# A change to a kernel

A Trainium2 kernel in Tile. Each change is traced through the code before it is run; then its result is given, and at the end why.

## The inputs

From the reference program:

~~~python
D_MODEL = 2048
BATCH = 1
SEQ = 512
DEPTH = 2
DEC_BATCH = 1
DEC_SEQ = 64
PAST_LEN = 128
CHUNK = 64
N_MIXERS = 2
N_A_LAYERS = (DEPTH + 1) // 2
N_B_LAYERS = DEPTH // 2
EPS = 1e-6
NEG_INF = -1e30
A_HEADS = 16
A_HEAD_DIM = D_MODEL // A_HEADS
A_WIDTH = A_HEADS * A_HEAD_DIM
A_LEFT_CHUNKS = 8
A_WINDOW = A_LEFT_CHUNKS * CHUNK
A_BAND = A_WINDOW + CHUNK
REL_CLIP = 128
A_SCALE = A_HEAD_DIM ** -0.5
B_HEADS = 16
B_NOPE = 128
B_ROPE = 64
B_V = 128
B_QK = B_NOPE + B_ROPE
B_Q_RANK = D_MODEL // 4
B_KV_RANK = 512
B_WIDTH = B_HEADS * B_V
B_IN = B_Q_RANK + B_KV_RANK + B_ROPE + B_WIDTH
B_SCALE = B_QK ** -0.5
ROPE_THETA = 10000.0
Q_BLOCK = 128
kernel_name = 'hybrid_chunkband_mla_streaming_step'
_drawn_inputs = setup_inputs
def setup_inputs(seed: int = 0) -> dict:
    key = jax.random.key(seed)
    ks = jax.random.split(key, 26)
    f32 = jnp.float32
    def nrm(k, shape, scale):
        return jax.random.normal(k, shape, f32) * scale
    def gain(k, shape):
        return 1.0 + 0.01 * jax.random.normal(k, shape, f32)
    a_cache = min(A_WINDOW, PAST_LEN)
    na, nb = N_A_LAYERS, N_B_LAYERS
    return {
        'x_prompt': nrm(ks[0], (BATCH, SEQ, D_MODEL), 1.0),
        'x_sample': nrm(ks[1], (DEC_BATCH, DEC_SEQ, D_MODEL), 1.0),
        'cache_a_k': nrm(ks[2], (na, DEC_BATCH, a_cache, A_HEADS, A_HEAD_DIM), 1.0),
        'cache_a_v': nrm(ks[3], (na, DEC_BATCH, a_cache, A_HEADS, A_HEAD_DIM), 1.0),
        'cache_b_ckv': nrm(ks[4], (nb, DEC_BATCH, PAST_LEN, B_KV_RANK), 1.0),
        'cache_b_krope': nrm(ks[5], (nb, DEC_BATCH, PAST_LEN, B_ROPE), 1.0),
        'a_ln': gain(ks[6], (na, D_MODEL)),
        'w_a_in': nrm(ks[7], (na, D_MODEL, 4 * A_WIDTH), D_MODEL ** -0.5),
        'a_q_norm': gain(ks[8], (na, A_HEAD_DIM)),
        'a_k_norm': gain(ks[9], (na, A_HEAD_DIM)),
        'a_rel_bias': nrm(ks[10], (na, A_HEADS, 2 * REL_CLIP + 1), 0.2),
        'w_a_out': nrm(ks[11], (na, A_WIDTH, D_MODEL), A_WIDTH ** -0.5),
        'b_ln': gain(ks[12], (nb, D_MODEL)),
        'w_b_in': nrm(ks[13], (nb, D_MODEL, B_IN), D_MODEL ** -0.5),
        'b_q_a_norm': gain(ks[14], (nb, B_Q_RANK)),
        'w_b_uq': nrm(ks[15], (nb, B_Q_RANK, B_HEADS * B_QK), B_Q_RANK ** -0.5),
        'b_kv_a_norm': gain(ks[16], (nb, B_KV_RANK)),
        'w_b_uk': nrm(ks[17], (nb, B_KV_RANK, B_HEADS * B_NOPE), B_KV_RANK ** -0.5),
        'w_b_uv': nrm(ks[18], (nb, B_KV_RANK, B_HEADS * B_V), B_KV_RANK ** -0.5),
        'b_q_nope_norm': gain(ks[19], (nb, B_NOPE)),
        'b_k_nope_norm': gain(ks[20], (nb, B_NOPE)),
        'b_q_rope_norm': gain(ks[21], (nb, B_ROPE)),
        'b_k_rope_norm': gain(ks[22], (nb, B_ROPE)),
        'w_b_out': nrm(ks[23], (nb, B_WIDTH, D_MODEL), B_WIDTH ** -0.5),
    }
def setup_inputs(seed=0):
    import zlib
    import numpy as np
    out = dict(_drawn_inputs(seed))
    spreads = {}
    factors = {'a_ln': 5.536,
     'a_q_norm': 8.0,
     'a_k_norm': 5.043,
     'a_rel_bias': 4.244,
     'b_ln': 5.72,
     'b_q_a_norm': 8.0,
     'b_kv_a_norm': 5.603,
     'b_q_nope_norm': 8.0,
     'b_k_nope_norm': 8.0,
     'b_q_rope_norm': 8.0,
     'b_k_rope_norm': 6.953,
     'cache_a_k': 8.0,
     'cache_a_v': 8.0}
    for name, (base, spread) in spreads.items():
        noise = np.random.default_rng([zlib.crc32(name.encode()), seed]).standard_normal(out[name].shape)
        drawn = base * np.exp(spread * noise) if base else spread * noise
        out[name] = __import__('jax').numpy.asarray(drawn.astype(out[name].dtype))
    for name, factor in factors.items():
        out[name] = (out[name] * factor).astype(out[name].dtype)
    return out
~~~

## The kernel

This version passes the check below. Parts that the changes do not touch are left out, as marked.

~~~python
import numpy as np
import concourse.bass as bass
import concourse.tile as tile
from concourse import mybir
F32 = mybir.dt.float32
F32R = mybir.dt.float32r
AF = mybir.ActivationFunctionType
ALU = mybir.AluOpType
P = 128
D = 2048
KT = 16
NS = 64
NP = 512
N = NS + NP
NC = 128
NK = NC + N
PK = NC + NS
H = 16
EPS = 1e-6
BIG = 1e30
HUGE = 3e38
A_SCALE = 128 ** -0.5
B_SCALE = 192 ** -0.5
WH = 512
G_LNA, G_LNB, G_CQ, G_CKV, G_AQ, G_AK, G_QN, G_KN, G_QR, G_KR = 0, 16, 32, 36, 40, 41, 42, 43, 44, 45
N_G = 46
class Order:
    def __init__(self, slots):
        self.now = 0.0
        self.free = {t: [0.0] * n for t, n in slots.items()}
        self.streams = []
        self.count = 0
    def spawn(self, rank, gen):
        self.streams.append([rank, self.count, gen, 0.0])
        self.count += 1
        self.streams.sort(key=lambda s: s[:2])
    def ready_at(self, w):
        if w is None:
            return 0.0
        if isinstance(w, str):
            return min(self.free[w])
        if callable(w):
            return 0.0 if w() else None
        return w
    def run(self):
        while self.streams:
            at = [(self.ready_at(s[3]), s) for s in self.streams]
            at = [(t, s) for t, s in at if t is not None]
            assert at, "streams wait for each other"
            go = next((s for t, s in at if t <= self.now), None)
            if go is None:
                self.now = min(t for t, _ in at)
                continue
            try:
                go[3] = next(go[2])
            except StopIteration:
                self.streams.remove(go)
    def take(self, tag):
        f = self.free[tag]
        f[f.index(min(f))] = float("inf")
    def give(self, tag, after):
        f = self.free[tag]
        f[f.index(float("inf"))] = self.now + after
class Weights:
    def __init__(self, load, parts, ahead):
        self.load, self.parts, self.ahead = load, list(parts), ahead
        self.next, self.got = 0, []
    def prefetch(self, n):
        while len(self.got) < n and self.next < len(self.parts):
            self.got.append(self.load(*self.parts[self.next]))
            self.next += 1
    def get(self, ahead=None):
        self.prefetch((self.ahead if ahead is None else ahead) + 1)
        return self.got.pop(0)
def build(tc, xT, wa_in, wa_out, wb_in, wuq, wuk, wuqr, wuv, wb_out, kcT, vc, ckvcT, krcT, gains, rtab,
          ident, cosT, sinT, yT, kT, vT, ckvT, krT):
    nc = tc.nc
    nc.scalar.preload_act_table_set("natural_log_exp_and_others")
    with tc.manual_schedule(engines={mybir.EngineType.PE}):
        encoder(tc, xT, wa_in, wa_out, wb_in, wuq, wuk, wuqr, wuv, wb_out, kcT, vc, ckvcT, krcT, gains, rtab,
                ident, cosT, sinT, yT, kT, vT, ckvT, krT)
def encoder(tc, xT, wa_in, wa_out, wb_in, wuq, wuk, wuqr, wuv, wb_out, kcT, vc, ckvcT, krcT, gains, rtab,
            ident, cosT, sinT, yT, kT, vT, ckvT, krT):
    nc = tc.nc
    ACT = nc.scalar
    V = nc.vector
    od_ = Order({"mm": 2, "st": 1, "x": 2})
    def pool(name, bufs=1, side="left", space=None):
        kw = dict(name=name, bufs=bufs)
        if space is None:
            kw["side"] = side
            kw["reuse_waits"] = "tile"
        else:
            kw["space"] = space
        g = tc.tile_pool(**kw)
        return g, g.__enter__()
    def close(g):
        g.__exit__(None, None, None)
    g_d, dram = pool("dram", space=bass.MemoryType.DRAM)
    g_p, psum = pool("psum", space=bass.MemoryType.PSUM)
    g_c, cp = pool("const")
    g_w, wp = pool("weights")
    x1d = dram.tile([D, N], F32, name="x1d")
    od = dram.tile([D, N], F32, name="od")
    qrd = dram.tile([D, N], F32, name="qrd")
    qd = dram.tile([D, N], F32, name="qd")
    def ps_of(tag, name):
        od_.take(tag)
        if tag == "x":
            return psum.tile([P, 512], F32, tag="x", bufs=2, name=name)
        return psum.tile([P, 2, 512], F32, tag=tag, bufs=2 if tag == "mm" else 1, name=name)
    def two(ap):
        return ap.rearrange("p (c n) -> p c n", c=2)
    def matmul(out, lhs, rhs, start, stop, **kw):
        n = rhs.shape[-1]
        if rhs.dtype == F32R:
            od_.now += (n / 2.4 + 3) / 1e3 if n >= 256 else 0.213
        else:
            od_.now += 4 * (n / 2.4 + 2) / 1e3
        nc.tensor.matmul(out, lhs, rhs, start=start, stop=stop, **kw)
    def transpose(out, in_):
        od_.now += 0.109 * in_.shape[-1] / P
        nc.tensor.transpose(out=out, in_=in_, identity=idt)
    idt = cp.tile([P, P], F32, name="idt")
    gn = cp.tile([P, N_G], F32, name="gn")
    nc.gpsimd.dma_start(gn, gains)
    nc.gpsimd.dma_start(idt, ident)
    ones = cp.tile([P, P], F32R, name="ones")
    V.memset(ones.bitcast(F32), 1.0)
    blk = cp.tile([P, P], F32R, name="blk")
    V.memset(blk.bitcast(F32), 0.0)
    V.memset(blk[0:64, 0:64].bitcast(F32), 1.0)
    V.memset(blk[64:128, 64:128].bitcast(F32), 1.0)
    gs = cp.tile([P, 8], F32, name="gs")
    epst = cp.tile([P, 1], F32, name="epst")
    V.memset(epst, EPS)
    onet = cp.tile([P, 1], F32, name="onet")
    V.memset(onet, 1.0)
    def gain(col, to, factor):
        V.tensor_scalar_mul(gs[:, to:to + 1], gn[:, col:col + 1], factor)
        return gs[:, to:to + 1]
    gaq = gain(G_AQ, 0, A_SCALE / 256)
    gak = gain(G_AK, 1, -1.0 / 256)
    gqn = gain(G_QN, 2, B_SCALE / 256)
    gkn = gain(G_KN, 3, -1.0 / 256)
    gqr = gain(G_QR, 4, B_SCALE / 128)
    gkr = gain(G_KR, 5, -1.0 / 128)
    gkva = cp.tile([P, 4], F32, name="gkva")
    V.tensor_scalar_mul(gkva, gn[:, G_CKV:G_CKV + 4], -1.0 / 1024)
    gcq = cp.tile([P, 4], F32, name="gcq")
    V.tensor_scalar_mul(gcq, gn[:, G_CQ:G_CQ + 4], -1.0 / 1024)
    def split(src, hi, lo):
        ACT.copy(hi, src)
        V.tensor_tensor(out=lo, in0=src, in1=hi.bitcast(F32), op=ALU.subtract)
    def split_g(src, col, hi, lo):
        ACT.activation(hi, src, AF.Identity, scale=col)
        V.scalar_tensor_tensor(out=lo, in0=src, scalar=col, in1=hi.bitcast(F32),
                               op0=ALU.mult, op1=ALU.subtract)
    def wload(src, name):
        raw = wp.tile([P, WH], F32, tag="wraw", bufs=WRAW, name=name + "r")
        hi = wp.tile([P, WH], F32R, tag="whi", bufs=WHL, name=name + "h")
        lo = wp.tile([P, WH], F32R, tag="wlo", bufs=WHL, name=name + "l")
        nc.sync.dma_start(raw if len(src.shape) == 2 else raw.rearrange("p (w n) -> p w n", w=src.shape[1]), src)
        split(raw, hi, lo)
        return hi, lo
    def parts_of(w2d, tiles, name, n=4):
        for m in tiles:
            for part in range(n):
                yield w2d[m * P:(m + 1) * P, part * WH:(part + 1) * WH], f"{name}{m}_{part}"
    def mm3(out, lhs, rhs, first, last):
        for j, (a, b) in enumerate(((0, 0), (0, 1), (1, 0))):
            for c in range(len(out)):
                matmul(out[c], lhs[a], rhs[c][b], start=first and j == 0, stop=last and j == 2)
    def proj(ps, ws, xs, width, nkt=KT):
        hh = width // 2
        for kt in range(nkt):
            if kt % 4 == 0:
                hi, lo = ws.get()
            s = slice(kt % 4 * P, kt % 4 * P + P)
            mm3([ps[:, c, :hh] for c in range(2)], (hi[:, s], lo[:, s]),
                [[x[:, c * hh:(c + 1) * hh] for x in xs[kt]] for c in range(2)], kt == 0, kt == nkt - 1)
            yield None
    def two_first(parts):
        parts = list(parts)
        return [parts[j // 2 + j % 2 * 4] for j in range(8)] + parts[8:]
    def both(pss, name, ws, xs, before):
        for m in range(2):
            yield "mm"
            pss.append(ps_of("mm", f"{name}{m}"))
        gens = [proj(ps, ws, xs, N) for ps in pss]
        for kt in range(KT):
            yield from before(kt)
            for g in gens[:1] if kt >= KT - 2 else gens:
                next(g)
                yield None
        yield from gens[1]
    def beside(gen, other, n):
        for j, w in enumerate(gen):
            yield w
            if j % n == 0:
                next(other, None)
    def block_operands(o, o2, pool, name):
        L, R = slice(0, 288), slice(288, 576)
        X = {1: [], 2: [], 3: [], 4: [], 5: [], 6: [], 7: []}
        for j in range(8):
            X[1].append([x[:, L] for x in o2[j]])
            X[2].append([x[:, L] for x in o2[j + 8]])
            X[3].append([x[:, R] for x in o2[j + 8]])
        def put(p, j, src):
            if p == 4:
                hi, lo = [x[:, R] for x in o2[j]]
            else:
                hi = pool.tile([P, 288], F32R, tag="T", bufs=48, name=f"{name}T{p}h{j}")
                lo = pool.tile([P, 288], F32R, tag="T", bufs=48, name=f"{name}T{p}l{j}")
            split(src, hi, lo)
            X[p].append((hi, lo))
        def less(out, a, b):
            V.tensor_tensor(out=out, in0=a, in1=b, op=ALU.subtract)
        def neither(out, a, b):
            V.scalar_tensor_tensor(out=out, in0=a, scalar=-1.0, in1=b, op0=ALU.mult, op1=ALU.subtract)
        def form():
            for j in range(8):
                a, b = o(j)
                less(a[:, L], a[:, L], a[:, R])
                put(5, j, a[:, L])
                less(a[:, R], b[:, R], a[:, R])
                put(7, j, a[:, R])
                neither(b[:, R], b[:, R], a[:, L])
                put(6, j, b[:, R])
                neither(b[:, L], b[:, L], b[:, R])
                late.append(b[:, L])
                yield None
        def last():
            for j in range(8):
                put(4, j, late[j])
        late = []
        return X, form(), last
    SEQ = 5, 1, 2, 6, 4, 7, 3
    def block_weights(w2d, pairs, raw_tile, sum_tile, name):
        def loads():
            for m1, m2 in pairs:
                S = {}
                def block(i, k, c):
                    m, part = (m1, m2)[i - 1], 2 * k - 2 + c
                    return w2d[m * P:(m + 1) * P, part * WH:(part + 1) * WH]
                def add(t, src):
                    nc.gpsimd.dma_start(t, src, accum_op=ALU.add)
                for p in SEQ:
                    for c in range(2):
                        n_ = f"{name}{m1}p{p}{c}"
                        if p == 5:
                            t = S[c] = sum_tile(n_)
                        elif p in (6, 3):
                            t = S[c]
                        else:
                            t = raw_tile(n_)
                        if p in (1, 7):
                            nc.sync.dma_start(t, block(1, 1, c))
                        elif p == 2:
                            nc.sync.dma_start(t, block(1, 2, c))
                        elif p == 4:
                            nc.sync.dma_start(t, block(2, 2, c))
                        elif p == 5:
                            nc.sync.dma_start(t, block(2, 1, c))
                        if p == 5:
                            add(t, block(2, 2, c))
                        elif p == 6:
                            add(t, block(1, 1, c))
                        elif p == 3:
                            add(t, block(1, 2, c))
                        elif p == 7:
                            add(t, block(2, 1, c))
                        yield t, n_
        raws = Ahead(loads(), LOADS)
        for _ in range(14 * len(pairs)):
            src, n_ = raws.get()
            hi = wp.tile([P, WH], F32R, tag="whi", bufs=WHL, name=n_ + "h")
            lo = wp.tile([P, WH], F32R, tag="wlo", bufs=WHL, name=n_ + "l")
            split(src, hi, lo)
            yield hi, lo
    class Ahead:
        def __init__(self, gen, n):
            self.gen, self.n, self.got = gen, n, []
        def fill(self, n):
            while len(self.got) < n:
                x = next(self.gen, None)
                if x is None:
                    break
                self.got.append(x)
        def get(self):
            self.fill(self.n + 1)
            return self.got.pop(0)
    def block_pairs(w2d, X, pairs, raw_tile, sum_tile, residual, out_tile, done, name):
        L, R = slice(0, 288), slice(288, 576)
        ws = Ahead(block_weights(w2d, pairs, raw_tile, sum_tile, name), WHL - 2)
        for m1, m2 in pairs:
            n_ = f"{name}{m1}"
            x1, x2 = residual(m1), residual(m2)
            y1, y2 = out_tile(m1), out_tile(m2)
            for p in SEQ:
                if p == 1:
                    yield "mm"
                    a = ps_of("mm", n_ + "a")[:, 0, :288]
                elif p in (5, 2, 4):
                    yield "x"
                    b = ps_of("x", f"{n_}p{p}")[:, :288]
                if p == 5:
                    c5 = b
                ps = a if p in (1, 6, 7) else c5 if p in (5, 3) else b
                for c in range(2):
                    hi, lo = ws.get()
                    for j in range(4):
                        s = slice(j * P, (j + 1) * P)
                        xh, xl = X[p][4 * c + j]
                        ends = c == 1 and j == 3
                        begins = p not in (6, 7, 3) and c == 0 and j == 0
                        matmul(ps, hi[:, s], xh, begins, False, skip_group_check=True)
                        matmul(ps, hi[:, s], xl, False, False, skip_group_check=True)
                        matmul(ps, lo[:, s], xh, False, ends, skip_group_check=True)
                        yield None
                with tc.high_priority():
                    if p == 7:
                        V.tensor_tensor(out=two(y2), in0=two(y2), in1=ps[:, None, :].to_broadcast((P, 2, 288)),
                                        op=ALU.subtract)
                    else:
                        y, h_, add, op = {5: (y2, R, x2, ALU.subtract), 1: (y1, L, x1, ALU.add),
                                          2: (y1, L, y1, ALU.add), 6: (y1, R, x1, ALU.add),
                                          4: (y2, L, x2, ALU.subtract), 3: (y1, R, y1, ALU.add)}[p]
                        V.tensor_tensor(out=y[:, h_], in0=add[:, h_], in1=ps, op=op)
                if p == 7:
                    od_.give("mm", L_M)
                elif p in (2, 4, 3):
                    od_.give("x", L_M)
            done(m1, y1)
            done(m2, y2)
    def square_sum(acc, src, tp, w, first, name):
        if first:
            ACT.activation(acc, src, AF.Square)
            return
        sq = tp("s1", F32, name + "sq")[:, :w]
        ACT.activation(sq, src, AF.Square)
        V.tensor_tensor(out=acc, in0=acc, in1=sq, op=ALU.add)
    def col_sums(sq, tp, w, ones_ap, name, wait=2.0):
        s2 = tp("s2", F32R, name + "s2")[:, :w]
        s3 = tp("s3", F32R, name + "s3")[:, :w]
        split(sq, s2, s3)
        h = w // 2
        yield od_.now + wait
        yield "st"
        st = ps_of("st", name + "st")
        for j, s in enumerate((s2, s3)):
            for c in range(2):
                matmul(st[:, c, :h], ones_ap, s[:, c * h:(c + 1) * h], start=j == 0, stop=j == 1)
        return st, sq, s2
# ... lines 355 to 370 left out
    def squares(src, tp, w, ones_ap, name):
        sq = tp("s1", F32, name + "sq")[:, :w]
        ACT.activation(sq, src, AF.Square)
        return (yield from col_sums(sq, tp, w, ones_ap, name, L_SQ))
    def rnorm(sums, n, w, base=None, coef=None, keep=None):
# ... lines 376 to 379 left out
        if plain:
            ACT.activation(two(t), ms, AF.Ln, scale=1.0 / n, bias=epst[:, 0:1])
        else:
            if base is None:
                V.tensor_scalar_add(two(keep), ms, n * EPS)
                ms = two(keep)
            else:
                V.scalar_tensor_tensor(out=ms, in0=two(base), scalar=coef, in1=ms, op0=ALU.mult, op1=ALU.add)
            ACT.activation(two(t), ms, AF.Ln, scale=1.0 / n)
        ACT.activation(y, t, AF.Exp, scale=-0.5)
        y = y.bitcast(F32)
        ACT.activation(t, y, AF.Square)
        V.scalar_tensor_tensor(out=two(t), in0=ms, scalar=n * EPS if plain else 0.0, in1=two(t),
                               op0=ALU.add, op1=ALU.mult)
        od_.give("st", L_ST)
        V.scalar_tensor_tensor(out=t, in0=t, scalar=3.0 * n, in1=y, op0=ALU.subtract, op1=ALU.mult)
        return t
    def scaled(raw, col, z):
        V.scalar_tensor_tensor(out=raw, in0=raw, scalar=col, in1=z, op0=ALU.mult, op1=ALU.mult)
    def raw_of(ps, tp, w, name):
        raw = tp("raw", F32, name)[:, :w]
        ACT.copy(two(raw), ps[:, :, :w // 2])
        od_.give("mm", L_M)
        return raw
    def gate(ps, rs, dst, tp, name):
        V.tensor_tensor(out=two(dst), in0=ps, in1=two(rs), op=ALU.mult)
        u = tp("s1", F32, name + "u")[:, :N]
        ACT.activation(u, dst, AF.Abs)
        ACT.activation(u, u, AF.Exp, scale=-1.0)
        ACT.activation(u, u, AF.Ln, bias=onet[:, 0:1])
        V.scalar_tensor_tensor(out=u, in0=dst, scalar=0.0, in1=u, op0=ALU.min, op1=ALU.subtract)
        ACT.activation(u, u, AF.Exp)
        V.tensor_tensor(out=dst, in0=dst, in1=u, op=ALU.mult)
    def softmax(s_ps, w, nb, pp, name):
        pr = pp.tile([P, 512], F32, tag="P", bufs=2, name=name + "P")[:, :w]
        sm = pp.tile([P, 4], F32, tag="sm", bufs=4, name=name + "sm")
        V.tensor_tensor_reduce(out=pr, in0=s_ps, in1=nb, op0=ALU.add, op1=ALU.min, scale=1.0,
                               scalar=HUGE, accum_out=sm[:, 0:1])
        od_.give("x", L_X)
        ACT.activation(pr, pr, AF.Exp, bias=sm[:, 0:1], scale=-1.0, accum_out=sm[:, 1:2])
        V.reciprocal(sm[:, 2:3], sm[:, 1:2])
        V.tensor_scalar_mul(pr, pr, sm[:, 2:3])
        return pr
    def attention(score, scored, tailing, nb, nbs, pt, late, pp, name):
        pr, done = {}, {}
        def s_tile(i):
            yield "x"
            s = ps_of("x", f"{name}s{i}")
            if i < 0:
                score(s[:, :256], 0, 0, 256)
                with tc.high_priority():
                    pr[i] = softmax(s[:, :PK], PK, nbs, pp, name + "s")
            else:
                w = (i + 1) * P
                score(s[:, :max(w, 256)], NS + i * P, PK, max(w, 256))
# ... lines 435 to 437 left out
        def t_tile(i):
# ... lines 439 to 441 left out
            if i < 0:
                transpose(tps[:, :P], pr[i][:, :P])
                transpose(tps[:NS, P:2 * P], pr[i][:, P:PK])
                pts = pp.tile([P, 2 * NS], F32, tag="pts", bufs=1, name=name + "pts")
# ... lines 446 to 448 left out
                pr[i] = pts
            else:
                for kt in range(i + 1):
                    transpose(tps[:, kt * P:(kt + 1) * P], pr[i][:, kt * P:(kt + 1) * P])
# ... lines 453 to 458 left out
        def o_tile(i):
# ... lines 460 to 465 left out
            if i < 0:
                matmul(o[:, :NS], vcache, pr[i][:, :NS], start=True, stop=False)
                matmul(o[:, :NS], vnew, pr[i][:NS, NS:], start=False, stop=True)
                c, n = 0, NS
            else:
                for kt in range(4):
                    q0 = min(kt, 2)
# ... lines 473 to 489 left out
    def make_pt(pp):
        pt = []
        for x in "hl":
            t = pp.tile([P, 13, P], F32R, name="pt" + x)
            V.memset(t[:, 11, :].bitcast(F32), 0.0)
            pt.append(t)
        return pt
    g_t1, t1 = pool("t1")
    g_o, op_ = pool("oa")
    g_at, ap_ = pool("atta", side="right")
    def tpa(tag, dt, name):
        return ap_.tile([P, N], dt, tag=tag, bufs={"acc": 1, "s1": S1A, "s2": S2A, "s3": S3A, "raw": 3}.get(tag, 2), name=name)
# ... lines 502 to 506 left out
    def load_x(kt):
        x = op_.tile([P, N], F32, tag="o", bufs=16, name=f"x{kt}")
        xs.append(x)
        nc.sync.dma_start(x, xT[kt * P:(kt + 1) * P, :])
        hi = t1.tile([P, N], F32R, tag="hl", bufs=32, name=f"hh{kt}")
        lo = t1.tile([P, N], F32R, tag="hl", bufs=32, name=f"hl{kt}")
        split_g(x, gn[:, G_LNA + kt:G_LNA + kt + 1], hi, lo)
        h.append((hi, lo))
# ... lines 515 to 517 left out
    EX = ap_.tile([P, N], F32, name="EX")
    rs = ap_.tile([P, N], F32, name="rs")
    ptA = make_pt(ap_)
    nbA = []
    for i in range(2):
        t = ap_.tile([P, 512], F32, name=f"nbA{i}")
# ... lines 524 to 527 left out
    def stats_a(acc):
        st = yield from col_sums(acc, tpa, N, ones, "lna", L_LN)
        z = rnorm(st, D, N, keep=EX)
        V.tensor_scalar_mul(rs, z, -0.5 / D)
        state["ln"] = od_.now + L_RS
    def head_a(hd):
        n_ = f"a{hd}"
        got = {}
        def qk_chain(which, ps):
            col = gak if which else gaq
            raw = raw_of(ps, tpa, N, f"{n_}raw{which}")
            if which:
                kc = ap_.tile([P, NC], F32, tag="kc", bufs=2, name=n_ + "kc")
# ... lines 541 to 547 left out
            if which == 0:
                hi = ap_.tile([P, N], F32R, tag="qh", bufs=1, name=n_ + "qh")
                lo = ap_.tile([P, N], F32R, tag="ql", bufs=1, name=n_ + "ql")
                split(raw, hi, lo)
            else:
                nc.gpsimd.dma_start(kT[hd * P:(hd + 1) * P, :], raw)
                hi = ap_.tile([P, NK], F32R, tag="kh", bufs=1, name=n_ + "kh")
                lo = ap_.tile([P, NK], F32R, tag="kl", bufs=1, name=n_ + "kl")
# ... lines 556 to 559 left out
        def v_chain(pss, tag):
# ... lines 561 to 568 left out
            vs = ap_.tile([P, 2, P], F32, tag="vs", bufs=2, name=n_ + "vs")
# ... lines 570 to 580 left out
            vh = ap_.tile([P, 512], F32R, tag="vh", bufs=1, name=n_ + "vh")
            vl = ap_.tile([P, 512], F32R, tag="vl", bufs=1, name=n_ + "vl")
# ... lines 583 to 585 left out
        def g_chain(ps):
            sg = op_.tile([P, N], F32, tag="o", bufs=16, name=n_ + "sg")
            if hd == 0:
                ACT.copy(two(sg), ps)
                od_.give("st", L_M)
                ps = two(sg)
            yield lambda: state["ln"]
            gate(ps, rs, sg, tpa, n_)
            if hd > 0:
                od_.give("mm", L_M)
            got["g"] = sg, max(od_.now, state["ln"]) + L_G
        def bias():
            T = ap_.tile([P, 256], F32, tag="T", bufs=2, name=n_ + "T")
            nc.sync.dma_start(T, rtab[hd * P:(hd + 1) * P, :])
            nb = nbA[hd % 2]
            nbs = ap_.tile([P, PK], F32, tag="nbs", bufs=1, name=n_ + "nbs")
            V.tensor_scalar(out=nb[:, 256:], in0=T, scalar1=T[:, 0:1], scalar2=-1.0,
                            op0=ALU.subtract, op1=ALU.mult)
            V.tensor_copy(nbs, nb[:, 256:256 + PK])
            V.memset(nb[0:64, 448:], BIG)
            return nb, nbs
        def attend():
            yield lambda: 0 in got and 1 in got
            (qh, ql), (kh, kl) = got[0], got[1]
            nb, nbs = bias()
            def score(out, q0, k0, n):
                mm3([out], (qh[:, q0:q0 + P], ql[:, q0:q0 + P]), [(kh[:, k0:k0 + n], kl[:, k0:k0 + n])],
                    True, True)
            def scored():
                state["scored"] = hd
            def late():
                if "v" not in got or "g" not in got:
                    return None
                vh, vl, vs = got["v"]
                return ([lambda kt, t=t: t[:, kt * P:(kt + 1) * P] for t in (vh, vl)],
                        vs[:, 0, :], vs[:NS, 1, :], got["g"])
            yield from attention(score, scored, lambda: None, nb, nbs, ptA, late, ap_, n_)
            oA[hd] = got["g"][0]
        od_.spawn(0, attend())
        if hd == 0:
            pq, pk, pg = (ps_of(tag, f"{n_}p{x}") for tag, x in (("mm", "q"), ("mm", "k"), ("st", "g")))
            pv = [ps_of("x", f"{n_}pv{c}") for c in range(2)]
            outs = [[p[:, c, :288] for c in range(2)] for p in (pq, pk)] + [[p[:, :288] for p in pv]]
            outs.append([pg[:, c, :288] for c in range(2)])
            acc = tpa("acc", F32, "lna_acc")
            for kt in range(KT):
                hi, lo = ws.get(3)
                for w in range(4):
                    s = slice(w * P, (w + 1) * P)
                    mm3(outs[w], (hi[:, s], lo[:, s]), [[x[:, c * 288:(c + 1) * 288] for x in h[kt]] for c in range(2)],
                        kt == 0, kt == KT - 1)
                yield None
                if kt + 4 < KT:
                    load_x(kt + 4)
                square_sum(acc, xs[kt], tpa, N, kt == 0, f"lna{kt}")
            od_.spawn(1, qk_chain(0, pq))
            od_.spawn(1, qk_chain(1, pk))
            od_.spawn(1, v_chain([p[:, None, :288] for p in pv], "x"))
            od_.spawn(1, g_chain(pg[:, :, :288]))
            od_.spawn(1, stats_a(acc))
            return
        for which in range(4):
            yield "mm"
            ps = ps_of("mm", f"{n_}p{which}")
            yield from proj(ps, ws, h, N)
            if which < 2:
                od_.spawn(1, qk_chain(which, ps))
            elif which == 2:
                od_.spawn(1, v_chain([ps[:, :, :288]], "mm"))
            else:
                od_.spawn(1, g_chain(ps[:, :, :288]))
    oA = [None] * H
    def layer_a():
        for hd in range(H):
            yield from head_a(hd)
        state["in"] = True
    def heads_a(kt):
        for j in range(kt, min(kt + 3, H)):
            if o2[j] is None:
                if j > kt and oA[j] is None:
                    break
                yield lambda: oA[j] is not None
                hi = t1.tile([P, N], F32R, tag="hl", bufs=32, name=f"oh{j}")
                lo = t1.tile([P, N], F32R, tag="hl", bufs=32, name=f"ol{j}")
                split(oA[j], hi, lo)
                o2[j] = hi, lo
    wo = Weights(wload, two_first(parts_of(wa_out, range(4), "wao")), 3)
    first = []
    def out_first_a():
        yield lambda: state["in"]
        yield from both(first, "ao", wo, o2, heads_a)
    od_.spawn(5, layer_a())
    od_.spawn(6, out_first_a())
    od_.run()
    close(g_at)
    g_T, Tp = pool("blocksa", side="right")
    X, form_a, last_a = block_operands(lambda j: (oA[j], oA[j + 8]), o2, Tp, "ao")
    g_ao, aop = pool("aout", side="right")
    def tpo(tag, dt, name):
        return aop.tile([P, N], dt, tag=tag, bufs=1 if tag in ("s1", "acc") else 2, name=name)
    acc = tpo("acc", F32, "lnb_acc")
    def raw_a(name):
        return op_.tile([P, WH], F32, tag="o", bufs=16, name=name)
    def residual_a(m):
        xr = tpo("xr", F32, f"xr{m}")
        nc.sync.dma_start(xr, xT[m * P:(m + 1) * P, :])
        return xr
    def done_a(m, x1):
        nc.gpsimd.dma_start(x1d[m * P:(m + 1) * P, :], x1)
        square_sum(acc, x1, tpo, N, m == 0, f"lnb{m}")
    def out_a():
        for m in range(4):
            xr = residual_a(m)
            if m < 2:
                ps = first[m]
            else:
                yield "mm"
                ps = ps_of("mm", f"ao{m}")
                yield from beside(proj(ps, wo, o2, N), form_a, 4)
            x1 = tpo("x1", F32, f"x1_{m}")
            V.tensor_tensor(out=two(x1), in0=ps[:, :, :288], in1=two(xr), op=ALU.add)
            od_.give("mm", L_M)
            done_a(m, x1)
        last_a()
        yield from block_pairs(wa_out, X, [(m, m + 1) for m in range(4, KT, 2)], raw_a, raw_a, residual_a,
                               lambda m: tpo("x1", F32, f"x1_{m}"), done_a, "ao")
    od_.spawn(5, out_a())
    od_.run()
    close(g_o)
    close(g_t1)
    g_b, bp = pool("keepb")
    rs = bp.tile([P, N], F32, name="rsb")
    ckv = [(bp.tile([P, NK], F32R, name=f"ckvh{m}"), bp.tile([P, NK], F32R, name=f"ckvl{m}")) for m in range(4)]
    KR = (bp.tile([P, NK], F32R, name="KRh"), bp.tile([P, NK], F32R, name="KRl"))
    sh_b, sl_b = (bp.tile([P, N], F32R, tag="sg", bufs=SGB, name=f"lnb_s{j}") for j in range(2))
    split(acc, sh_b, sl_b)
    close(g_ao)
    close(g_T)
    g_x1, x1p = pool("x1", side="right")
    g_l, lp = pool("lat")
    g_r, lrp = pool("latraw")
    def tpl(tag, dt, name):
        if tag == "raw":
            return lrp.tile([P, N], dt, tag=tag, bufs=RAWB, name=name)
        bufs = {"s1": SB, "s2": SB, "s3": S3}.get(tag, 1)
        return lp.tile([P, N], dt, tag=tag, bufs=bufs, name=name)
    h = []
    for m in range(KT):
        x1 = tpl("raw", F32, f"bx{m}")
        nc.sync.dma_start(x1, x1d[m * P:(m + 1) * P, :])
        hi = x1p.tile([P, N], F32R, tag="x1", bufs=32, name=f"bh{m}")
        lo = x1p.tile([P, N], F32R, tag="x1", bufs=32, name=f"bl{m}")
        split_g(x1, gn[:, G_LNB + m:G_LNB + m + 1], hi, lo)
        h.append((hi, lo))
    cq = [(lp.tile([P, N], F32R, name=f"cqh{m}"), lp.tile([P, N], F32R, name=f"cql{m}")) for m in range(4)]
    EX = lp.tile([P, N], F32, name="EXb")
    cos = lp.tile([P, N], F32, name="cos")
    sin = lp.tile([P, N], F32, name="sin")
    nc.gpsimd.dma_start(cos, cosT)
    nc.gpsimd.dma_start(sin, sinT)
    flag = {"ln": False, "cq": False, "ckv": 0, "scored": -1, "gates": 0, "heads": 0, "rot": 0, "prepared": 0, "tail": -1}
    gates, heads, vals = {}, {}, {}
    raws = []
    def stats_b():
        yield od_.now + L_LB
        yield "st"
        st = ps_of("st", "lnb_st")
        for j, s in enumerate((sh_b, sl_b)):
            for c in range(2):
                matmul(st[:, c, :288], ones, s[:, c * 288:(c + 1) * 288], start=j == 0, stop=j == 1)
        z = rnorm((st, lp.tile([P, N], F32, tag="s1", bufs=SB, name="lnb_t"), sl_b), D, N, keep=EX)
        V.tensor_scalar_mul(rs, z, -0.5 / D)
        flag["ln"] = True
    def rope(x, name):
        sw = tpl("sw", F32, name + "sw")
        for j in range(4):
            i = j ^ 1
            nc.sync.dma_start(sw[j * 32:(j + 1) * 32, :], x[i * 32:(i + 1) * 32, :])
        V.tensor_tensor(out=x, in0=x, in1=cos, op=ALU.mult)
        V.tensor_tensor(out=sw, in0=sw, in1=sin, op=ALU.mult)
        V.tensor_tensor(out=x, in0=x, in1=sw, op=ALU.add)
    cq_acc = lp.tile([P, N], F32, name="cq_acc")
    ckv_acc = lp.tile([P, N], F32, name="ckv_acc")
    def q_latent(m, ps):
        raw = raw_of(ps, tpl, N, f"cqraw{m}")
        raws.append(raw)
        square_sum(cq_acc, raw, tpl, N, m == 0, f"cq{m}")
        if m < 3:
            return
        mine = raws[:]
        raws.clear()
        yield lambda: flag["ln"]
        st = yield from col_sums(cq_acc, tpl, N, ones, "cq", 6.0)
        z = rnorm(st, 512, N, base=EX, coef=512 * EPS / D)
        for j in range(4):
            scaled(mine[j], gcq[:, j:j + 1], z)
            split(mine[j], *cq[j])
        yield od_.now + L_CQ
        flag["cq"] = True
    def kv_latent(m, ps):
        raw = raw_of(ps, tpl, N, f"ckvraw{m}")
        raws.append(raw)
        square_sum(ckv_acc, raw, tpl, N, m == 0, f"ckv{m}")
        cc = lp.tile([P, NC], F32, tag="cc", bufs=1, name=f"cc{m}")
        nc.sync.dma_start(cc, ckvcT[m * P:(m + 1) * P, :])
        split(cc, ckv[m][0][:, :NC], ckv[m][1][:, :NC])
        if m < 3:
            return
        st = yield from col_sums(ckv_acc, tpl, N, ones, "ckv", 6.0)
        z = rnorm(st, 512, N, base=EX, coef=512 * EPS / D)
        for j in range(4):
            scaled(raws[j], gkva[:, j:j + 1], z)
            nc.gpsimd.dma_start(ckvT[j * P:(j + 1) * P, :], raws[j])
            split(raws[j], ckv[j][0][:, NC:], ckv[j][1][:, NC:])
    def rotary_key(ps):
        raw = raw_of(ps, tpl, N, "krraw")
        st = yield from squares(raw, tpl, N, blk, "kr")
        scaled(raw, gkr, rnorm(st, 64, N, base=EX, coef=64 * EPS / D))
        rope(raw, "kr")
        nc.gpsimd.dma_start(krT, raw[:64, :])
        split(raw, KR[0][:, NC:], KR[1][:, NC:])
        cc = lp.tile([P, NC], F32, tag="cc", bufs=1, name="krc")
        nc.sync.dma_start(cc, krcT)
        split(cc, KR[0][:, :NC], KR[1][:, :NC])
    def gate_of(hd, ps, tp):
        yield lambda: flag["ln"]
        sg = bp.tile([P, N], F32, tag="sg", bufs=SGB, name=f"g{hd}sg")
        gate(ps[:, :, :288], rs, sg, tp, f"g{hd}")
        od_.give("mm", L_M)
        gates[hd] = sg, od_.now + L_G
    def latents():
        ws = Weights(wload, parts_of(wb_in, LAT, "wb"), LAHEAD)
        for m in LAT:
            yield "mm"
            ps = ps_of("mm", f"lat{m}")
            yield from proj(ps, ws, h, N)
            od_.spawn(1, q_latent(m, ps) if m < 4 else kv_latent(m - 4, ps) if m < 8 else rotary_key(ps)
                      if m == 8 else gate_of(m - 9, ps, tpl))
    def queries():
        order = []
        for pr in range(8):
            order += parts_of(wuqr, [pr], "wr", 1)
            order += parts_of(wuq, [2 * pr, 2 * pr + 1], "wq", 1)
        wr = Weights(wload, order, 1)
        wr.prefetch(1)
        yield lambda: flag["cq"]
        for n in range(24):
            pr, j = n // 3, n % 3
            yield lambda: flag["rot"] >= n - DEEP
            yield "mm"
            ps = ps_of("mm", f"u{n}")
            yield from proj(ps, wr, cq, N, 4)
            od_.spawn(1, query_chain(2 * pr + j - 1, ps) if j else rotary_chain(pr, ps))
    def query_chain(hd, ps):
        n_ = f"q{hd}"
        raw = raw_of(ps, tpl, N, n_ + "raw")
        st = yield from squares(raw, tpl, N, ones, n_)
        scaled(raw, gqn, rnorm(st, P, N))
        nc.gpsimd.dma_start(qd[hd * P:(hd + 1) * P, :], raw)
        yield od_.now + L_CH
        flag["rot"] += 1
    def rotary_chain(pr, ps):
        n_ = f"r{pr}"
        raw = raw_of(ps, tpl, N, n_ + "raw")
        st = yield from squares(raw, tpl, N, blk, n_)
        scaled(raw, gqr, rnorm(st, 64, N))
        rope(raw, n_)
        hi = tpl("qrh", F32R, n_ + "hi")
        lo = tpl("qrl", F32R, n_ + "lo")
        split(raw, hi, lo)
        for j in range(2):
            a = slice(j * 64, j * 64 + 64)
            r0 = (2 * pr + j) * P
            nc.sync.dma_start(qrd[r0:r0 + 64, :], hi[a, :].bitcast(F32))
            nc.sync.dma_start(qrd[r0 + 64:r0 + 128, :], lo[a, :].bitcast(F32))
        yield od_.now + L_CH
        flag["rot"] += 1
    od_.spawn(0, stats_b())
    od_.spawn(5, latents())
    od_.spawn(3, queries())
    od_.run()
    close(g_r)
    close(g_l)
    g_h, hp = pool("headsb")
    def tph(tag, dt, name):
        return hp.tile([P, NK], dt, tag=tag, bufs={"s1": S1H, "s2": S2H, "s3": 1}.get(tag, 2), name=name)
    mask = hp.tile([P, 512], F32, name="mask")
    V.memset(mask, 0.0)
    V.memset(mask[0:64, 448:], BIG)
    ptB = make_pt(hp)
    o2, since = [None] * H, [0.0] * H
    def gates_b():
        ws = Weights(wload, parts_of(wb_in, range(11, 25), "wb"), 1)
        for hd in range(2, H):
            yield lambda: flag["heads"] >= hd - GA
            yield "mm"
            ps = ps_of("mm", f"g{hd}")
            for _ in proj(ps, ws, h, N):
                flag["gates"] += hd == H - 1
                yield None
            yield lambda: flag["heads"] >= hd - SGB + 1
            od_.spawn(2, gate_of(hd, ps, tph))
    def prepare():
        order = []
        for hd in range(H):
            order += parts_of(wuk, [hd], "wk", 1)
            if hd % 2 == 0:
                order += parts_of(wuv, [hd // 2], "wv", 2)
        ws = Weights(wload, order, 1)
        for hd in range(H):
            yield lambda: flag["scored"] >= hd - 2
            yield "mm"
            ps = ps_of("mm", f"b{hd}k")
            yield from proj(ps, ws, ckv, NK, 4)
            od_.spawn(1, key_chain(hd, ps))
            if hd % 2 == 0:
                yield lambda: flag["heads"] >= hd - VA
                yield from values_of(hd // 2, [ws.get(), ws.get(0)])
    def values_of(pr, w):
        n_ = f"v{pr}"
        VH = hp.tile([P, 4, 256], F32R, tag="VH", bufs=2, name=n_ + "VH")
        VL = hp.tile([P, 4, 256], F32R, tag="VL", bufs=2, name=n_ + "VL")
        VS = hp.tile([P, 2, 256], F32, tag="VS", bufs=2, name=n_ + "VS")
        for blkset in ((0, 128), (192, 320, 448, 576)):
            yield "mm"
            ps = ps_of("mm", f"{n_}v{len(blkset)}")
            pv = ps.rearrange("p a (b n) -> p (a b) n", n=256)
            for j, t0 in enumerate(blkset):
                for kt in range(4):
                    mm3([pv[:, j, :]], [x[:, t0:t0 + P] for x in ckv[kt]],
                        [[x[:, kt % 2 * 256:(kt % 2 + 1) * 256] for x in w[kt // 2]]], kt == 0, kt == 3)
                    yield None
            with tc.high_priority():
                if len(blkset) == 2:
                    ACT.copy(VS[:, 0, :], pv[:, 0, :])
                    V.tensor_copy(VS[:NS, 1, :], pv[:NS, 1, :])
                else:
                    split(pv, VH, VL)
            od_.give("mm", L_V)
        vals[pr] = VH, VL, VS
    got = {}
    def key_chain(hd, ps):
        n_ = f"b{hd}k"
        raw = raw_of(ps, tph, NK, n_ + "raw")
        st = yield from halves(raw, tph, NK, n_)
        t0 = od_.now
        scaled(raw, gkn, rnorm(st, P, NK))
        yield lambda: flag["scored"] >= hd - 1
        hi = hp.tile([P, NK], F32R, tag="kh", bufs=1, name=n_ + "h")
        lo = hp.tile([P, NK], F32R, tag="kl", bufs=1, name=n_ + "l")
        split(raw, hi, lo)
        yield max(t0 + L_RN, od_.now + L_SP)
        got[hd, 1] = hi, lo
    def fetch():
        for hd in range(H):
            n_ = f"b{hd}q"
            raw = hp.tile([P, N], F32, tag="qf", bufs=1, name=n_ + "f")
            nc.gpsimd.dma_start(raw, qd[hd * P:(hd + 1) * P, :])
            yield lambda: flag["scored"] >= hd - 1
            qr = hp.tile([P, N], F32R, tag="QR", bufs=1, name=n_ + "QR")
            nc.gpsimd.dma_start(qr, qrd[hd * P:(hd + 1) * P, :])
            hi = hp.tile([P, N], F32R, tag="qh", bufs=1, name=n_ + "h")
            lo = hp.tile([P, N], F32R, tag="ql", bufs=1, name=n_ + "l")
            split(raw, hi, lo)
            yield od_.now + L_SP
            got[hd, 0] = hi, lo, qr
    def attend_one(hd):
        yield lambda: (hd, 0) in got and (hd, 1) in got and flag["tail"] >= hd - 1
        yield from attend(hd)
    def attend(hd):
        n_ = f"b{hd}"
        (qh, ql, qr), (kh, kl) = got[hd, 0], got[hd, 1]
        def score(out, q0, k0, n):
            mm3([out], (qh[:, q0:q0 + P], ql[:, q0:q0 + P]), [(kh[:, k0:k0 + n], kl[:, k0:k0 + n])], True, False)
            matmul(out, qr[:, q0:q0 + P], KR[0][:, k0:k0 + n], start=False, stop=False)
            matmul(out, qr[:, q0:q0 + P], KR[1][:, k0:k0 + n], start=False, stop=True)
        def scored():
            flag["scored"] = hd
        def tailing():
            flag["tail"] = hd
        def late():
            if hd // 2 not in vals or hd not in gates:
                return None
            VH, VL, VS = vals[hd // 2]
            c0 = (hd % 2) * P
            return ([lambda kt, t=t: t[:, kt, c0:c0 + P] for t in (VH, VL)], VS[:, 0, c0:c0 + P],
                    VS[:NS, 1, c0:c0 + P], gates[hd])
        yield from attention(score, scored, tailing, mask, mask[:, :PK], ptB, late, hp, n_)
        flag["heads"] = hd + 1
        sg = gates[hd][0]
        nc.gpsimd.dma_start(od[hd * P:(hd + 1) * P, :], sg)
        if hd >= H - DIRECT:
            yield lambda: flag["gates"] == KT and o2[hd - 1] is not None
            out_split(hd, sg)
    def out_split(kt, o):
        hi = x1p.tile([P, N], F32R, tag="x1", bufs=32, name=f"boh{kt}")
        lo = x1p.tile([P, N], F32R, tag="x1", bufs=32, name=f"bol{kt}")
        split(o, hi, lo)
        o2[kt] = hi, lo
        since[kt] = od_.now
    def reload(kt):
        o = tph("s1", F32, f"bo{kt}")[:, :N]
        nc.sync.dma_start(o, od[kt * P:(kt + 1) * P, :])
        out_split(kt, o)
    def reloads():
        for j in range(H - DIRECT):
            yield lambda: flag["gates"] > j and flag["heads"] > j
            reload(j)
            yield od_.now + L_RE
    def heads_in(kt):
        yield lambda: o2[kt] is not None
        yield since[kt] + 4.0
    wo = Weights(wload, two_first(parts_of(wb_out, range(4), "wbo")), 3)
    first = []
    def out_first():
        yield lambda: flag["gates"] == KT
        yield from both(first, "bo", wo, o2, heads_in)
# ... lines 1003 to 1009 left out
    od_.run()
    close(g_h)
    close(g_b)
    g_bo, bo = pool("bout")
    def raw_b(name):
        return bo.tile([P, WH], F32, tag="o", bufs=16, name=name)
    def residual_b(m):
        xr = bo.tile([P, N], F32, tag="xr", bufs=2, name=f"bxr{m}")
        nc.sync.dma_start(xr, x1d[m * P:(m + 1) * P, :])
        return xr
    def out_tile_b(m):
        return bo.tile([P, N], F32, tag="y", bufs=2, name=f"by{m}")
    def done_b(m, y):
        nc.gpsimd.dma_start(yT[m * P:(m + 1) * P, :], y)
    def pair_b(j):
        t = []
        for kt in (j, j + 8):
            t.append(bo.tile([P, N], F32, tag="o", bufs=16, name=f"bf{kt}"))
            nc.gpsimd.dma_start(t[-1], od[kt * P:(kt + 1) * P, :])
        return t
    oB = Ahead((pair_b(j) for j in range(8)), 5)
    X, form_b, last_b = block_operands(lambda j: oB.get(), o2, bo, "bo")
    def out_b():
        for m in range(4):
            xr = residual_b(m)
            if m < 2:
                ps = first[m]
            else:
                yield "mm"
                ps = ps_of("mm", f"bo{m}")
# ... lines 1040 to 1048 left out
    od_.run()
    close(g_bo)
    close(g_x1)
    for g in (g_w, g_c, g_p, g_d):
        close(g)
L_G, L_CQ, L_M, L_V, L_LN, L_HA, L_LB = 5.8, 10.0, 1.5, 5.0, 5.0, 8.0, 4.0
ATT = "t0 s2 t1 s3 o-1 t2 t3"
DIRECT, GA, WRAW, WHL, SGB, DEEP, VA, LOADS = 2, 2, 3, 5, 2, 2, 2, 3
LAT = (0, 1, 2, 3, 8, 4, 5, 6, 7, 9, 10)
LAHEAD = 1
RAWB, SB, S1H, S2H, S3 = 7, 4, 3, 1, 1
S1A, S2A, S3A, L_RS = 3, 2, 1, 5.0
L_SQ, L_RN, L_SP, L_X, L_SM, L_T, L_RE, L_CH, L_ST = 7.0, 11.5, 4.6, 2.3, 3.5, 2.9, 1.2, 4.0, 4.0
_OUTS = [("yT", (D, N)), ("kT", (D, N)), ("vT", (D, N)), ("ckvT", (512, N)), ("krT", (64, N))]
def lay_out(x_prompt, x_sample, cache_a_k, cache_a_v, cache_b_ckv, cache_b_krope, a_ln, w_a_in, a_q_norm, a_k_norm,
# ... lines 1064 to 1066 left out
    def tiles(w, width=P):
        k, m = w.shape
        return c(np.asarray(w).reshape(k // P, P, m // width, width).transpose(2, 1, 0, 3).reshape(
            m // width * P, k // P * width))
# ... lines 1071 to 1085 left out
    f["krcT"] = c(np.tile(np.asarray(cache_b_krope)[0, 0].T, (2, 1)))
    def cols(v):
        return np.asarray(v)[0].reshape(-1, P).T
    def twice(v):
        return np.tile(np.asarray(v)[0], 2)[:, None]
# ... lines 1091 to 1104 left out
def kernel(**inputs):
# ... lines 1106 to 1109 left out
    args = {k: nc.dram_tensor(k, a.shape, F32, kind="ExternalInput").ap() for k, a in arrays.items()}
    for k, s in _OUTS:
        args[k] = nc.dram_tensor(k, s, F32, kind="ExternalOutput").ap()
# ... lines 1113 to 1115 left out
    def tok(a):
        return np.ascontiguousarray(a[:, :NS].T)[None], np.ascontiguousarray(a[:, NS:].T)[None]
# ... lines 1118 to 1122 left out
    def heads(a):
        return a.reshape(1, 1, a.shape[1], H, P)
    return yp, ys, heads(kp), heads(vp), cp[None], rp[None], heads(ks), heads(vs), cs[None], rs[None]
~~~

## The check

Each version is built for the chip and then run in the instruction-level simulator with its race detector on. The run must end, and the outputs must be finite and agree with the reference within bounds. A version can fail by a data race, a semaphore race, a deadlock, NaN or inf, wrong values, a read of memory that it has not written, or a refusal by the build. The simulator fills memory that was never written with NaN and refuses most reads of bytes that still belong to an earlier tile. Tile gives a tile its slot at its first write; tiles of one tag take their slots in the order in which the code first writes them, while other ready work may be reordered; a deadlock over slots is found when the kernel is built.

## Change 1, to the kernel above

~~~diff
--- before.py
+++ after.py
@@ -210,8 +210,8 @@
             if p == 4:
                 hi, lo = [x[:, R] for x in o2[j]]
             else:
-                hi = pool.tile([P, 288], F32R, tag="T", bufs=48, name=f"{name}T{p}h{j}")
-                lo = pool.tile([P, 288], F32R, tag="T", bufs=48, name=f"{name}T{p}l{j}")
+                hi = pool.tile([P, 288], F32R, tag=f"T{p}", bufs=16, name=f"{name}T{p}h{j}")
+                lo = pool.tile([P, 288], F32R, tag=f"T{p}", bufs=16, name=f"{name}T{p}l{j}")
             split(src, hi, lo)
             X[p].append((hi, lo))
         def less(out, a, b):
@@ -723,10 +723,14 @@
     close(g_T)
     g_x1, x1p = pool("x1", side="right")
     g_l, lp = pool("lat")
-    g_r, lrp = pool("latraw")
+    g_r0, lr0 = pool("latraw0")
+    g_r1, lr1 = pool("latraw1")
+    turn = [-1]
     def tpl(tag, dt, name):
         if tag == "raw":
-            return lrp.tile([P, N], dt, tag=tag, bufs=RAWB, name=name)
+            turn[0] += 1
+            k = turn[0] % RAWB
+            return (lr1 if k < 3 else lr0).tile([P, N], dt, tag=f"raw{k}", bufs=1, name=name)
         bufs = {"s1": SB, "s2": SB, "s3": S3}.get(tag, 1)
         return lp.tile([P, N], dt, tag=tag, bufs=bufs, name=name)
     h = []
@@ -864,7 +868,8 @@
     od_.spawn(5, latents())
     od_.spawn(3, queries())
     od_.run()
-    close(g_r)
+    close(g_r1)
+    close(g_r0)
     close(g_l)
     g_h, hp = pool("headsb")
     def tph(tag, dt, name):
~~~

### Trace

1. The diff, in order.
 - `put` in `block_operands`: tag `"T"` with `bufs=48` becomes `f"T{p}"` with `bufs=16`, shape [128, 288], in pool `Tp` for layer a and in `bo` for layer b.
 - Pool `latraw` becomes `latraw0` and `latraw1`, both left side, opened in that order. `turn = [-1]` is new.
 - `tpl("raw", ...)`: one tag `raw` with `bufs=RAWB` (7) becomes seven tags `raw0`..`raw6`, one slot each. `k = turn % 7` picks the tag; k < 3 lives in `lr1`, the rest in `lr0`.
 - Closing: `g_r1`, then `g_r0`, then `g_l`.

2. Can a T tag need more than 16 slots? `form` calls `put(5,..)`, `put(7,..)` and `put(6,..)` once for each of j = 0..7. Each makes hi and lo, so 16 tiles per tag. `put(4, ..)` takes the `if` branch and makes no tile. Three tags of 16 give the old 48 slots of 1152 bytes. No tile ever waits for an earlier one. The tag `T` in `bias` belongs to `ap_`, another pool. That hunk closes.

3. Space and nesting of the raw pools. Seven tiles of 2304 bytes before, seven after (3 in `lr1`, 4 in `lr0`). `lr1` is opened last and closed first, so the left stack unwinds in order. `turn` is set before the first `tpl` call in the `bx` loop. The names `g_r` and `lrp` have no printed use left. All users are on the same engines with the same shapes, so operand legality is unchanged.

4. What changes is who waits for whom. Before, a raw tile took any of 7 free slots. Now raw number n (from 0) waits for exactly raw number n-7 to be released. Does any raw live longer than seven allocations?
 - `bx0`..`bx15` are numbers 0..15, each read by one `split_g` right after its load. Short-lived.
 - `cqraw0`..`cqraw3` are 16..19 (k = 2, 3, 4, 5), held in `raws` until `q_latent(3)` scales and splits them.
 - `krraw` is 20 (k = 6).
 - `ckvraw0`..`ckvraw3` are held in `raws` from their projection until `scaled(raws[j], ...)` and `split(raws[j], ...)` in `kv_latent(3)`, that is after `m == 7`.
 - The query raws from `query_chain` and `rotary_chain` come in between, once `flag["cq"]` is set.

5. The order, by `od_.now`, with t = 0 at the end of the projection for m = 3. A projection costs 16 * 6 * 0.123 = 11.8 us. `col_sums(..., "cq", 6.0)` is emitted at about 6, and the scaling and splitting of numbers 16..19 right behind it. `flag["cq"]` follows after `L_CQ` = 10, near 16.5. m = 8 ends near 12.3 and gives `krraw`, 20. m = 4 starts then. At 16.5 `queries()` (rank 3) goes ahead of `latents()` (rank 5) each time an `mm` slot is free.
 - u0: projection of 4 * 6 * 0.123 = 3 us, raw 21 near 19.5 (k = 0). It waits on 14, `bx14`: free.
 - u1, raw 22 near 24.4, behind 15. u2, raw 23 near 29, behind 16, `cqraw0`, whose last use was emitted near 6.5: free.
 - `flag["rot"] >= n - DEEP` lets about three chains be open. A chain needs `L_SQ` 7 plus `L_CH` 4, so about one query per 4 to 5 us thereafter. u3, u4 are 24, 25, behind 17, 18: released.
 - m = 4 gets only the time left over, and ends near 40, so `ckvraw0` is about number 26 or 27.

6. Is the exact number important? Call it c. Number c+7 has the same k as c and waits for `ckvraw0`. Between c and the last use of `ckvraw0` lie the projections of m = 5, 6 and 7: 35 us of PE time at the lowest rank, plus 6 us before the `ckv` sums. Queries take the PE first, at 3 us each, so this stretch lasts far beyond 35 us. Even at one query per 5 us, seven query raws fit in 35 us, and `ckvraw1` and `ckvraw2` count as well. About 18 of the 24 queries still remain at that point. Number c+7 is therefore emitted while m = 5 or 6 is being projected, most likely a query raw.

7. Would the old code have stalled there too? Held at once: four ckv raws plus at most three open query chains (`DEEP` = 2 gives u(n-2), u(n-1), u(n)), which is seven, equal to `RAWB`. Any of the others being free was enough. With fixed tags that freedom is gone: free tags of other k do not help number c+7.

8. Can the wait still be met by reordering? The first write of number c+7 is `ACT.copy(two(raw), ps[...])`. It needs the release of `ckvraw0`.
 - The release follows `scaled(raws[0], gkva[...], z)`, where z comes from `rnorm(st, ...)` and st from the `ckv` `col_sums` matmuls.
 - Those sums read `ckv_acc`, which includes `ckvraw3`, which needs the projection for m = 7.
 - PE is under `tc.manual_schedule(engines={mybir.EngineType.PE})`, so its instructions stay in the order emitted.
 - The chain of number c+7 emits its own sums matmuls (`squares`, `L_SQ` = 7 us later), reading values derived from number c+7. They stand in PE order before the rest of m = 6 or 7, and so before the `ckv` sums.
 So: copy into c+7 waits for `ckvraw0`'s release; that waits for PE work behind the sums of c+7; those wait for the copy. It is a closed circle. Other engines may be reordered, but no reordering on ACT or VectorE cuts it. The unread `ps` also keeps one of the two `mm` slots, a second block of the same kind.

9. Do the left-out lines bear on this? Part of `rnorm` is hidden, but its printed use of `od_` is only `give("st", L_ST)`. The other hidden parts (`halves`, `attention`, `out_b`, head functions) belong to other phases. The circle rests on printed lines.

10. Weighing. The T tags close by a count of 16, the pool nesting closes by order, and space is unchanged. The round-robin raw tags do not close: raw c+7 needs `ckvraw0`, which stays alive across more than seven allocations and is released only by PE work queued behind it. No data is read early, since the tile waits instead. The fault is certain under the fixed PE order and would be met while the build assigns slots, before any value exists. Forecast: a deadlock over slots found by the build.

Verdict before the run: it deadlocks (chance of passing: 4 in 100).

### Result

The version deadlocked.

~~~text
DeadlockException: Deadlock detected!
Tile q6raw_14983 (needed by I-14984, InstTensorCopy from kernel.py::401) is waiting for a slot of tag 'raw4' of pool 'latraw0' (bufs=1); all of that tag's slots are held by ckvraw0_14482.
Tile wq9_0h_15180 (needed by I-15183, InstTensorCopy from kernel.py::153) is waiting for a slot of tag 'whi' of pool 'weights' (bufs=5); all of that tag's slots are held by wb6_0h_14866, wb6_1h_15074, wb6_2h_15155, wq8_0h_15111, wr4_0h_15008.
Tile wq10_0r_15332 (needed by I-15335, InstDMACopy from kernel.py::163) is waiting for a slot of tag 'wraw' of pool 'weights' (bufs=3); all of that tag's slots are held by wb6_3r_15301, wq9_0r_15179, wr5_0r_15263.
If the tiles on a line above must be live at the same time, raise bufs= for their tag or give some of them another tag.
  line 1118, in kernel: with tile.TileContext(nc) as tc:
~~~

## Trying a fix

Steps 6 and 8 found it. ckvraw0 is raw 25 (tag raw4); q6raw is raw 32, so c = 25 and c+7 = 32. The wraw and whi lines follow from that stall. A repair must keep the held latent raws out of the query rotation.

~~~diff
--- before.py
+++ after.py
@@ -729,6 +729,9 @@
     def tpl(tag, dt, name):
         if tag == "raw":
-            turn[0] += 1
-            k = turn[0] % RAWB
+            if name[0] == "c":
+                k = 3 + int(name[-1])
+            else:
+                turn[0] += 1
+                k = turn[0] % 3
             return (lr1 if k < 3 else lr0).tile([P, N], dt, tag=f"raw{k}", bufs=1, name=name)
         bufs = {"s1": SB, "s2": SB, "s3": S3}.get(tag, 1)
~~~

cqraw and ckvraw use raw3 to raw6 by their own m; cqraw is finished before ckvraw with the same m. All others rotate over raw0 to raw2. Query n then waits for query n-3, whose chain flag["rot"] >= n - DEEP has closed; u2 waits for krraw, about 13 us older. The space stays at seven tiles. The new risk is the tighter three-slot rotation, also for bx, whose tiles are short-lived. A pass is likely. Chance of passing: 91 in 100.

The patched version passed the check.

The run confirms the split between held and short-lived raws; the patched version was not run on a chip. It cures the fault for the check and keeps seven tags and both pools, but gives up the rotation over seven: other raws overlap over three slots. "must keep the held latent raws out" is false: by step 7 a shared seven-slot tag also suffices. "about 13 us older" is about 17 by step 5's times.

## Why change 1 failed

Only a slot of its own tag serves a tile, by the message and the code. Before the change one tag `raw` held seven slots, so any freed slot served, and `flag["rot"] >= n - DEEP` kept the open query chains at three beside four latent raws. With `bufs=1` per tag, each tile's last use must not depend on work ordered behind the next request of its tag.

On a chip. The build stops while the instructions are being ordered, so no program exists and nothing reaches a chip.

The trace in hindsight. The trace's forecast was right. Steps 4, 6 and 8 decided it: fixed distance seven, a `ckvraw0` that outlives it, and the fixed PE order.

Step 5: "u3, u4 are 24, 25" and "`ckvraw0` is about number 26 or 27" are false; u3 is 24, `ckvraw0` 25 and u4 26. Step 6: "About 18 of the 24 queries still remain" is two low; four had made their raw tile when `ckvraw0` was made, so 20 were still to come. Also "`ckvraw1` and `ckvraw2` count as well" is false; all seven numbers after 25 were query-side raws, so the blocked one came before `ckvraw1`.

The timing in steps 5 and 6 was an estimate. Step 7's count of seven for the shared tag agrees with the kernel before the change, which passed. The patched version relies on the same bound of three open query chains, now with three slots that the `bx` raws and `krraw` also use.

To carry over. When a shared tag with several slots is split into round-robin tags of one slot, check whether any tile outlives that many later requests. If so, check whether its release depends on work placed, in a fixed engine order, behind the request that reuses its slot.
